# A change to a kernel

A Trainium2 kernel in raw Bass. Each change is traced through the code before it is run; then its result is given, and at the end why.

## The inputs

From the reference program:

~~~python
D_MODEL = 1024
BATCH = 1
SEQ = 1024
DEPTH = 2
DEC_BATCH = 8
DEC_SEQ = 8
PAST_LEN = 4096
PAGE_SIZE = 128
N_META = 16
W_A = D_MODEL // 4
W_B = D_MODEL // 4
W_C = D_MODEL // 2
D_MIX = W_A + W_B + W_C
H_A = 4
BW_A = W_A // H_A
CONV_W = 4
LRU_C = 8.0
HD_B = 64
H_B = W_B // HD_B
LORA_W = 32
LORA_A = 32
GN_EPS = 64e-5
H_C = 8
V_DIM = W_C // H_C
NOPE_DIM = 64
ROPE_DIM = 32
Q_RANK = D_MODEL // 4
KV_RANK = D_MODEL // 4
ROPE_THETA = 10000.0
Q_BLOCK = 128
ATTN_SCALE = (NOPE_DIM + ROPE_DIM) ** -0.5
DN_ALPHA = (2 * DEPTH) ** 0.25
DN_BETA = (8 * DEPTH) ** -0.25
_SEG = (W_A, W_A, W_B, W_B, Q_RANK, KV_RANK, ROPE_DIM, W_C)
D_IN = sum(_SEG)
SPLIT_IDX = tuple(int(i) for i in np.cumsum(_SEG)[:-1])
F32 = jnp.float32
NEG_INF = -1e30
kernel_name = 'hymba_rglru_rwkv7_mla_step'
~~~

The reference program's inputs, by name, type and shape:

~~~text
x_prompt: float32 [1, 1024, 1024]
x_sample: float32 [8, 8, 1024]
cache_ckv: float32 [2, 320, 128, 256]
cache_krope: float32 [2, 320, 128, 32]
state_conv: float32 [2, 8, 3, 256]
state_lru: float32 [2, 8, 256]
state_shift: float32 [2, 8, 256]
state_wkv: float32 [2, 8, 4, 64, 64]
page_table: int32 [8, 32]
meta_tokens: float32 [16, 1024]
w_in: float32 [2, 1024, 2080]
conv_w: float32 [2, 4, 256]
conv_b: float32 [2, 256]
lru_wr: float32 [2, 4, 64, 64]
lru_br: float32 [2, 256]
lru_wi: float32 [2, 4, 64, 64]
lru_bi: float32 [2, 256]
lru_lambda: float32 [2, 256]
rk_mix: float32 [2, 5, 256]
rk_wr: float32 [2, 256, 256]
rk_wk: float32 [2, 256, 256]
rk_wv: float32 [2, 256, 256]
rk_w0: float32 [2, 256]
rk_w1: float32 [2, 256, 32]
rk_w2: float32 [2, 32, 256]
rk_a0: float32 [2, 256]
rk_a1: float32 [2, 256, 32]
rk_a2: float32 [2, 32, 256]
rk_kk: float32 [2, 256]
rk_ka: float32 [2, 256]
rk_rk: float32 [2, 4, 64]
rk_gn_g: float32 [2, 256]
rk_gn_b: float32 [2, 256]
q_norm: float32 [2, 256]
kv_norm: float32 [2, 256]
w_uq: float32 [2, 256, 768]
w_uk: float32 [2, 256, 8, 64]
w_uv: float32 [2, 256, 8, 64]
w_out: float32 [2, 1024, 1024]
ln_g: float32 [2, 1024]
ln_b: float32 [2, 1024]
~~~

## The kernel

This version passes the check below. Parts that the changes do not touch are left out, as marked.

~~~python
from contextlib import ExitStack
import numpy as np
import concourse.bass as bass
from concourse import mybir
F32 = mybir.dt.float32
I32 = mybir.dt.int32
U32 = mybir.dt.uint32
ALU = mybir.AluOpType
ACT = mybir.ActivationFunctionType
AX = mybir.AxisListType.X
P = 128
DEPTH = 2
D = 1024
DK = D // P
N_META, SEQ = 16, 1024
TP = N_META + SEQ
NB, TS = 8, 8
NS = NB * TS
T = TP + NS
# ... lines 20 to 28 left out
H_C, NOPE, ROPE, VD = 8, 64, 32, 64
R = 256
PAGE, N_PAGES, N_POOL = 128, 32, 320
PAST = PAGE * N_PAGES
SCALE = (NOPE + ROPE) ** -0.5
ALPHA = (2 * DEPTH) ** 0.25
NEG = -1e30
# ... lines 36 to 41 left out
CH = 32
# ... lines 43 to 47 left out
for _n, _w in (("conv_w", 2 * CW), ("conv_b", 2), ("br", 2), ("bi", 2), ("lam", 2), ("mix", 10),
               ("qn", 2), ("kvn", 2)):
    PF[_n] = sum(w for _, w in PF.values()), _w
NPF = sum(w for _, w in PF.values())
PR = ["w0", "a0", "kk", "ka", "rk", "gn_g", "gn_b"]
C_ID, C_MD, C_ME, C_MS, C_MI, C_B32, C_ONE, C_GT, C_CAUS = range(9)
C_SQ = 9 * P
# ... lines 55 to 63 stand in the diff
    j = np.arange(P)[None, :]
    sq = [i == j,
          (i < j) & (i // 16 == j // 16),
          (i // 32 == j // 32) & (i // 16 < j // 16),
# ... lines 68 to 75 left out
    half = ROPE // 2
    inv = np.power(np.float32(10000.0), np.float32(-2.0) * np.arange(half, dtype=np.float32) / np.float32(ROPE))
    pos = np.concatenate([np.arange(TP), np.tile(PAST + np.arange(TS), NB)]).astype(np.float32)
    ang = (pos[None, :] * inv.astype(np.float32)[:, None]).astype(np.float32).astype(np.float64)
    cos, sin = np.cos(ang), np.sin(ang)
    c[64:96, C_ROPE:C_ROPE + T] = np.concatenate([cos, cos])
    c[96:128, C_ROPE:C_ROPE + T] = np.concatenate([-sin, sin])
# ... lines 83 to 90 stand in the diff
    return c
WORK = 31800
def carve(work, *shapes):
    at, out = 0, []
# ... lines 95 to 112 left out
def decoder(nc, consts, xT, x_tok, w_z, lru_w, pf, prow, lnrow, sconv, slru, sshift,
# ... lines 114 to 116 left out
    with ctx:
# ... lines 118 to 122 left out
        m.wuk, m.wukT, m.wuv, m.w_out, m.cache_ckv, m.cache_kr, m.pages_at = \
# ... lines 124 to 126 left out
        def sb(name, shape, dt=F32):
            return ctx.enter_context(nc.sbuf_tensor(name, shape, dt))
        m.layer_sems = []
        def sem(name, per_layer=True):
            s = ctx.enter_context(nc.semaphore(name))
            if per_layer:
                m.layer_sems.append(s.num)
            return s
        m.sem = sem
        m.psum = ctx.enter_context(nc.psum_tensor("psum", [P, 8, 512], F32))
        m.bank = [m.psum[:, i, :] for i in range(8)]
        m.const = sb("const_sb", [P, C_N])
        m.mixed = sb("mixed", [P, DK, T])
        m.ub = sb("ub", [P, 2, 1 + RROWS])
# ... lines 141 to 150 stand in the diff
        s_copy = sem("s_copy", False)
        xT_sb, = carve(m.work, (DK, T))
        with nc.Block() as block:
            @block.sync
            def _(sp):
                sp.dma_start(m.const[:, :], m.consts).then_inc(s_const, 16)
# ... lines 157 to 181 left out
def project_block(nc, m):
    sem, layer, const = m.sem, m.layer, m.const
# ... lines 184 to 209 left out
    mixed, ub, ckv, cq, kr = m.mixed, m.ub, m.ckv, m.cq, m.kr
# ... lines 211 to 215 left out
    one = const[:, C_ONE * P:(C_ONE + 1) * P]
# ... lines 217 to 221 left out
    with nc.Block() as block:
# ... lines 223 to 304 left out
        def _(act):
# ... lines 306 to 311 left out
            for job, i in Z_JOBS:
# ... lines 313 to 342 left out
                if job == "tanh":
                    act.wait_ge(s_c8, 6)
                    act.wait_ge(s_auxe, 12)
                    for b in range(2):
                        nc.scalar.activation(th[:, b, :], r_sb[:, b, :], ACT.Tanh,
                                             scale=c8[:, 1, b:b + 1]).then_inc(s_tanh, 1)
                if job == "exp":
                    act.wait_ge(s_tanh, 2)
                    for b in range(2):
                        nc.scalar.activation(r_sb[:, b, :], r_sb[:, b, :], ACT.Exp,
                                             scale=c8[:, 0, b:b + 1]).then_inc(s_exp, 1)
# ... lines 354 to 368 left out
            def link(ins):
                chain[0] += 1
                ins.then_inc(s_dve, 1)
                dve.wait_ge(s_dve, chain[0])
# ... lines 373 to 461 left out
def rwkv_block(nc, m):
    sem, layer, const = m.sem, m.layer, m.const
# ... lines 464 to 496 left out
    s_on = sem("s_on")
# ... lines 498 to 504 left out
     akv, wt, u, ob, stats, mv, on) = carve(
# ... lines 506 to 510 left out
    ident = const[:, 0:P]
    LOGD = 0.5 * float(np.exp(-0.5))
# ... lines 513 to 535 left out
    with nc.Block() as block:
# ... lines 537 to 546 left out
            def link(ins):
                chain[0] += 1
                ins.then_inc(s_pool, 1)
                pool.wait_ge(s_pool, chain[0])
# ... lines 551 to 607 left out
            def sums(t, _):
                pe.wait_ge(s_sg, t + 1)
                pe.wait_ge(s_rkve, t + 1)
                for i, c in enumerate((C_MI, C_MS, C_GT)):
                    nc.tensor.matmul(bank[6 + i // 2][:, (i % 2) * WA:(i % 2 + 1) * WA], sqc(c), logd,
                                     start=True, stop=True)
                for k in range(2):
                    last = nc.tensor.matmul(bank[7][:, WA + 4 * k:WA + 4 * k + 4], logd[:, k * P:(k + 1) * P],
                                            sqc(C_B32)[:, 0:P:CH], start=True, stop=True)
                last.then_inc(s_cum, 1)
# ... lines 618 to 650 left out
            def turn(t, hf):
                n = 2 * t + hf + 1
                pe.wait_ge(s_prode, n)
                if t >= 1:
                    pe.wait_ge(s_ev["wt"], 2 * t - 1 + hf)
                for p in range(2):
                    nc.tensor.transpose(bank[2 + hf][:, p * P:(p + 1) * P], ndt[:, hf, p, :], ident)
                for p in range(2):
                    last = nc.tensor.matmul(bank[2 + hf][:, 2 * P + p * HD:2 * P + (p + 1) * HD], akt[:, hf, p, :],
                                            v_sb[:, t % 3, head(hf, p)], start=True, stop=True)
                last.then_inc(s_pe["turn"], 1)
# ... lines 662 to 764 left out
        def _(act):
# ... lines 766 to 781 left out
            def sums(t, _):
                act.wait_ge(s_cum, t + 1)
                for i, (src, sign) in enumerate(((bank[6][:, 0:WA], -1.0), (bank[6][:, 0:WA], 1.0),
                                                 (bank[6][:, WA:2 * WA], -1.0), (bank[7][:, 0:WA], -1.0))):
                    nc.scalar.activation(dec[:, i, :], src, ACT.Exp, scale=sign * LOGD)
                nc.scalar.activation(pc[:, t % 3], bank[7][:, WA:WA + 8].rearrange("p (k c) -> p k c", k=2), ACT.Exp,
                                     scale=-LOGD).then_inc(s_p, 1)
# ... lines 789 to 791 left out
            def turn(t, hf):
                act.wait_ge(s_pe["turn"], 2 * t + hf + 1)
                nc.scalar.copy(nd[:, hf].rearrange("p a b -> p (a b)"), bank[2 + hf][:, 0:2 * P])
                nc.scalar.copy(akv[:, hf].rearrange("p a b -> p (a b)"), bank[2 + hf][:, 2 * P:3 * P]) \
                    .then_inc(s_ev["turn"], 1)
# ... lines 797 to 806 left out
        def _(dve):
            bank = m.bank
            chain, mark = [0], [0]
            def link(ins):
                chain[0] += 1
                ins.then_inc(s_dve, 1)
                dve.wait_ge(s_dve, chain[0])
# ... lines 814 to 874 left out
            def turn(t, hf):
                dve.wait_ge(s_prode, 2 * t + hf + 1)
                nc.vector.tensor_tensor(z[:, hf, 0, :].rearrange("p (a n) -> p a n", a=2), ndt[:, hf],
                                        halves(ident), ALU.add).then_inc(s_z0, 1)
            def factor(name, zi, turned, before):
                def stage(t, hf):
                    dve.wait_ge(before, 2 * t + hf + 1)
                    dve.wait_ge(s_pe[name], 2 * t + hf + 1)
                    at = 0
                    if turned is not None:
                        nc.vector.tensor_copy(turned[:, hf].rearrange("p a b -> p (a b)"), bank[2 + hf][:, 0:2 * P])
                        at = 2 * P
                    nc.vector.tensor_tensor(z[:, hf, zi + 1, :], z[:, hf, zi, :], bank[2 + hf][:, at:at + 2 * P],
                                            ALU.add).then_inc(s_ev[name], 1)
                return stage
            def wus(t, hf):
                dve.wait_ge(s_pe["wu"], 2 * t + hf + 1)
                nc.vector.tensor_tensor(wu[:, hf].rearrange("p a b -> p (a b)"), y[:, hf].rearrange("p a b -> p (a b)"),
                                        bank[2 + hf][:, 0:2 * P], ALU.add).then_inc(s_ev["wu"], 1)
            def read(t, c):
# ... lines 895 to 897 left out
                nc.vector.tensor_tensor(
                    u[rows].rearrange("p f (b j) -> p b f j", b=2),
                    m.psum[rows, 0:2, 0:P].rearrange("p b (f j) -> p b f j", f=2),
                    wu[rows, :, 1, :].rearrange("p f (b j) -> p b f j", b=2), ALU.add).then_inc(s_u, 1)
# ... lines 902 to 909 left out
            def norm(t, _):
                dve.wait_ge(s_o2, t + 1)
                if t >= 1:
                    dve.wait_ge(s_on, t)
# ... lines 914 to 921 left out
                nc.vector.tensor_scalar(mv[:, :, 2], mv[:, :, 1], GN_EPS, None, ALU.add).then_inc(s_var, 1)
# ... lines 923 to 926 left out
            def scale(t, _):
# ... lines 928 to 934 left out
                last.then_inc(s_on, 1)
# ... lines 936 to 955 left out
Q_TILES = [(t * P, min(P, TP - t * P)) for t in range(RT_P)]
PAIRS = H_C // 2
def prompt_block(nc, m):
    sem, layer, const = m.sem, m.layer, m.const
# ... lines 960 to 962 left out
    s_k = sem("s_k")
    s_ke = sem("s_ke")
    s_q = sem("s_q")
    s_qe = sem("s_qe")
# ... lines 967 to 972 stand in the diff
    s_max = sem("s_max")
    s_p = sem("s_p")
    s_pt = sem("s_pt")
# ... lines 976 to 981 left out
    wuq, wuk, wuv, wukT, val, kt, qt, pr, pT, o_sb, mx, sm, rt, rsum = carve(
        m.work, (2, H_C, P), (2, H_C * NOPE), (2, H_C * VD), (H_C, R), (RT_P, H_C * VD), (2, T), (2, T),
        (2, 9 * P), (2, 9 * P), (RT_P, H_C * VD), (2,), (4,), (NG, G), (3, 4))
    ident = const[:, 0:P]
    ckv, cq, kr = m.ckv, m.cq, m.kr
# ... lines 987 to 990 left out
    n_q = len(Q_TILES)
# ... lines 992 to 1003 left out
    def project(pe, h):
        if h >= 1:
            pe.wait_ge(s_p, n_q * h)
            pe.wait_ge(s_pte, per_head * h)
            pe.wait_ge(s_oe, n_q * h - 1)
# ... lines 1009 to 1024 left out
    def scores(pe, h, t):
# ... lines 1026 to 1031 left out
        if t == 0:
            pe.wait_ge(s_qle, h + 1)
# ... lines 1034 to 1041 left out
    def turn(pe, h, t):
        i = n_q * h + t
        lo, n = Q_TILES[t]
        pe.wait_ge(s_p, i + 1)
        at = group_at(h, t)
        for g in range(n_groups(t)):
            if at + g >= 2:
                pe.wait_ge(s_pte, at + g - 1)
            for c in range(4 * g, min(4 * g + 4, t + 1)):
                w = Q_TILES[c][1]
                last = nc.tensor.transpose(m.bank[4 + (at + g) % 2][0:w, (c % 4) * P:(c % 4) * P + n],
                                           pr[0:n, i % 2, c * P:c * P + w], ident[0:n, 0:n])
            last.then_inc(s_pt, 1)
    def weigh(pe, h, t):
        i = n_q * h + t
        lo, n = Q_TILES[t]
        at = group_at(h, t)
        if i >= 2:
            pe.wait_ge(s_oe, i - 1)
        out = m.bank[6 + i % 2][0:n, 0:VD]
        for c in range(t + 1):
            pe.wait_ge(s_pte, at + c // 4 + 1)
            w = Q_TILES[c][1]
            last = nc.tensor.matmul(out, pT[0:w, i % 2, c * P:c * P + n], val[0:w, c, h * VD:(h + 1) * VD],
                                    start=c == 0, stop=c == t)
        last.then_inc(s_o, 1)
    def maxima(dve, link, h, t):
        i = n_q * h + t
        lo, n = Q_TILES[t]
        dve.wait_ge(s_s, i + 1)
        diag = score_bank(i, lo // 512)[0:n, lo % 512:lo % 512 + n]
        link(nc.vector.tensor_tensor(diag, diag, const[0:n, C_CAUS * P:C_CAUS * P + n], ALU.add))
        if i >= 2:
            dve.wait_ge(s_p, i - 1)
        for b, (a, w) in enumerate(parts(t)):
            last = nc.vector.tensor_reduce(sm[0:n, b:b + 1], score_bank(i, b)[0:n, 0:w], AX, ALU.max)
        link(last)
        if t >= 4:
            link(nc.vector.tensor_reduce(sm[0:n, 0:1], sm[0:n, 0:len(parts(t))], AX, ALU.max))
        nc.vector.tensor_scalar(mx[0:n, i % 2:i % 2 + 1], sm[0:n, 0:1], -SCALE, None, ALU.mult).then_inc(s_max, 1)
    def take(dve, h, t):
        i = n_q * h + t
        lo, n = Q_TILES[t]
        for g in range(n_groups(t)):
            at = group_at(h, t) + g
            dve.wait_ge(s_pt, at + 1)
# ... lines 1088 to 1107 left out
    with nc.Block() as block:
        @block.sync
        def _(sp):
            sp.dma_start(wuv, m.wuv[layer]).then_inc(s_wt, 16)
# ... lines 1112 to 1117 stand in the diff
            for t, (lo, n) in enumerate(Q_TILES):
                if t >= 2:
                    pe.wait_ge(s_ve, t - 1)
                for k in range(2):
# ... lines 1122 to 1124 left out
            pe.wait_ge(s_ve, n_q)
# ... lines 1126 to 1137 left out
            for t, (lo, n) in enumerate(Q_TILES):
                pe.wait_ge(s_oe, n_q * (H_C - 1) + t + 1)
# ... lines 1140 to 1146 left out
        def _(act):
            for t, (lo, n) in enumerate(Q_TILES):
                act.wait_ge(s_v, t + 1)
                nc.scalar.copy(val[0:n, t, :], m.bank[6 + t % 2][0:n, :]).then_inc(s_ve, 1)
            for h in range(H_C):
                if h % 2 == 0:
                    act.wait_ge(s_k, h // 2 + 1)
                    for j in range(2):
                        for n in range(NG):
                            last = nc.scalar.copy(kt[0:NOPE, j, span(n)], k_bank[n][j * NOPE:(j + 1) * NOPE, 0:G])
                    last.then_inc(s_ke, 1)
                act.wait_ge(s_q, h + 1)
                for n in range(NG):
# ... lines 1160 to 1167 stand in the diff
                    act.wait_ge(s_max, i + 1)
                    if i >= 2:
                        act.wait_ge(s_pt, group_at(h, t) - (n_groups((t - 1) % n_q)))
                    for b, (a, w) in enumerate(parts(t)):
                        last = nc.scalar.activation(pr[0:n, i % 2, a:a + w], score_bank(i, b)[0:n, 0:w], ACT.Exp,
                                                    bias=mx[0:n, i % 2:i % 2 + 1], scale=SCALE,
                                                    accum_out=rsum[0:n, i % 3, b:b + 1])
                    last.then_inc(s_p, 1)
        @block.vector
        def _(dve):
            chain = [0]
            def link(ins):
                chain[0] += 1
                ins.then_inc(s_dve, 1)
                dve.wait_ge(s_dve, chain[0])
            for h in range(2):
                nc.vector.tensor_copy(kt[64:96, h, :], kr[64:96, :]).then_inc(s_krc, 1)
            for h in range(H_C):
                dve.wait_ge(s_q, h + 1)
                for n in range(NG):
                    rope = const[:, C_ROPE + n * G:C_ROPE + (n + 1) * G]
                    nc.vector.tensor_tensor(qt[64:96, h % 2, span(n)], q_bank[n][64:96, 0:G], rope[64:96], ALU.mult)
                    last = nc.vector.tensor_tensor(rt[64:96, n, :], q_bank[n][96:P, 0:G], rope[96:P], ALU.mult)
                link(last)
# ... lines 1192 to 1198 stand in the diff
                        maxima(dve, link, h, t + 1)
                    if t >= 1:
                        finish(dve, link, h, t - 1)
                    if t + 2 == n_q:
                        maxima(dve, link, h, t + 1)
                    take(dve, h, t)
                finish(dve, link, h, n_q - 1)
            for t, (lo, n) in enumerate(Q_TILES):
                dve.wait_ge(s_yt, t + 1)
# ... lines 1208 to 1382 stand in the diff
                j = 64 * (h % 2)
                for k in range(2):
                    last = nc.tensor.matmul(m.bank[h % 2][j:j + VD, 0:NS], wuv[:, k, h * VD:(h + 1) * VD],
                                            olat[:, k, h, :], start=k == 0, stop=k == 1)
# ... lines 1387 to 1412 stand in the diff
            def link(ins):
# ... lines 1414 to 1480 stand in the diff
    s_wo = [sem(f"s_wo{i}") for i in range(2)]
    s_ln = sem("s_ln")
    s_x = [sem(f"s_x{i}") for i in range(2)]
    s_y = sem("s_y")
# ... lines 1485 to 1497 left out
    ident = const[:, 0:P]
# ... lines 1499 to 1503 left out
    with nc.Block() as block:
# ... lines 1505 to 1520 left out
        def _(pe):
            def transposes(t):
                lo, n = TOK_TILES[t]
                pe.wait_ge(s_hn, t + 1)
                for half in range(2):
                    if t >= 2:
                        pe.wait_ge(s_tre, 2 * (t - 2) + half + 1)
                    for k in range(4):
                        b = 4 * half + k
                        last = nc.tensor.transpose(tb[t % 2][half][:, k * P:k * P + n],
                                                   h[0:n, t % 2, b * P:b * P + P], ident[0:n, 0:n])
                    last.then_inc(s_tr, 1)
            for t, (lo, n) in enumerate(TOK_TILES):
                if t >= 2:
                    pe.wait_ge(s_ye, t - 1)
                for half in range(2):
                    pe.wait_ge(s_wo[half], 16)
# ... lines 1538 to 1545 left out
        def _(act):
            for t, (lo, n) in enumerate(TOK_TILES):
                for half in range(2):
                    act.wait_ge(s_tr, 2 * t + half + 1)
# ... lines 1550 to 1553 left out
        def _(pool):
            for t, (lo, n) in enumerate(TOK_TILES):
                pool.wait_ge(s_var, t + 1)
                nc.gpsimd.tensor_tensor(mv[0:n, t % 2, 3:4], mv[0:n, t % 2, 2:3],
                                        const[0:n, C_EPS + 1:C_EPS + 2], ALU.pow).then_inc(s_rstd, 1)
# ... lines 1559 to 1564 left out
            def link(ins):
                chain[0] += 1
                ins.then_inc(s_dve, 1)
                dve.wait_ge(s_dve, chain[0])
# ... lines 1569 to 1592 left out
def kernel(**inputs):
# ... lines 1594 to 1608 left out
    ua, ga, ub, gb, cq, ckv, kr, gc = [_np.arange(a, b) for a, b in zip(seg[:-1], seg[1:])]
# ... lines 1610 to 1667 left out
    ckv = r["o_ckv"].transpose(0, 3, 2, 1).reshape(L, T, R)
# ... lines 1669 to 1679 left out
~~~

## The check

Each version is built for the chip and then run in the instruction-level simulator with its race detector on. The run must end, and the outputs must be finite and agree with the reference within bounds. A version can fail by a data race, a semaphore race, a deadlock, NaN or inf, wrong values, a read of memory that it has not written, or a refusal by the build. The simulator fills memory that was never written with NaN and refuses most reads of bytes that still belong to an earlier tile.

## Change 1, to the kernel above

~~~diff
--- before.py
+++ after.py
@@ -55,9 +55,9 @@
 C_ROPE = C_SQ
 C_ROW = C_ROPE + T
 C_NEW = C_ROW + RT
-C_EPS = C_NEW + NS
+C_EPS = C_NEW + 2 * TS
 C_N = C_EPS + 4
-KEYS = 4
+KEYS = 8
 def constants():
     c = np.zeros((P, C_N), np.float32)
     i = np.arange(P)[:, None]
@@ -83,8 +83,8 @@
     row = np.arange(RROWS)
     held = (row < TP) | ((row >= RS0) & ((row - RS0) % CH < TS))
     c[:, C_ROW:C_ROW + RT] = held.reshape(RT, P).T
-    t = np.arange(NS)[None, :] % TS
-    c[:, C_NEW:C_NEW + NS] = np.where((i < TS) & (i <= t), 0.0, NEG)
+    k = np.arange(2 * TS)[None, :]
+    c[:, C_NEW:C_NEW + 2 * TS] = np.where((k // TS == i // 64) & (k % TS <= i % TS), 0.0, NEG)
     c[:, C_EPS] = 1e-6
     c[:, C_EPS + 1] = -0.5
     c[:, C_EPS + 2] = np.arange(P) % (PAGE // KEYS)
@@ -141,10 +141,13 @@
         m.cq = sb("cq", [P, 2, T])
         m.ckv = sb("ckv", [P, 2, T])
         m.kr = sb("kr", [P, T])
-        m.qlat = sb("qlat", [P, 2, H_C, NS])
-        m.qr = sb("qr", [ROPE, H_C, NS])
+        m.qlat = sb("qlat", [P, 2, NB, NS])
+        m.qr = sb("qr", [ROPE, NB, NS])
         m.pfs = sb("pfs", [P, NPF])
         m.work = sb("work", [P, WORK])
+        m.qrep = m.work[:, WORK - 9 * H_C * NS:WORK - H_C * NS].rearrange(
+            "p (k c n) -> p k c n", k=2, c=P // CH)
+        m.qrr = m.work[:, WORK - H_C * NS:WORK]
         m.pages = sb("pages", [P, NB * N_PAGES // KEYS], U32)
         pages_in = sb("pages_in", [P, NB * N_PAGES // KEYS], I32)
         s_const = sem("s_const", False)
@@ -967,6 +970,8 @@
     s_qd = sem("s_qd")
     s_krc = sem("s_krc")
     s_ql = sem("s_ql")
+    s_qr = sem("s_qr")
+    m.s_qrep = sem("s_qrep")
     s_qle = sem("s_qle")
     s_s = sem("s_s")
     s_mask = sem("s_mask")
@@ -1112,6 +1117,15 @@
             sp.dma_start(wuk, m.wuk[layer]).then_inc(s_wt, 16)
             sp.dma_start(wuq, m.wuq[layer].rearrange("p k (h n) -> p k h n", h=H_C)).then_inc(s_wt, 16)
             sp.dma_start(wukT[0:NOPE], m.wukT[layer]).then_inc(s_wt, 16)
+            sp.wait_ge(s_qle, H_C)
+            for a in range(P // CH):
+                for c in range(P // CH):
+                    sp.dma_start(m.qrep[CH * a:CH * (a + 1), :, c],
+                                 m.qlat[CH * c:CH * (c + 1)].rearrange("p k b n -> p k (b n)")).then_inc(m.s_qrep, 16)
+            sp.wait_ge(s_qr, H_C)
+            for a in range(P // CH):
+                sp.dma_start(m.qrr[CH * a:CH * (a + 1)],
+                             m.qr[:, :, :].rearrange("p b n -> p (b n)")).then_inc(m.s_qrep, 16)
         @block.tensor
         def _(pe):
             pe.wait_ge(s_wt, N_W)
@@ -1160,8 +1174,8 @@
                     last = nc.scalar.copy(qt[0:NOPE, h % 2, span(n)], q_bank[n][0:NOPE, 0:G])
                 last.then_inc(s_qe, 1)
                 act.wait_ge(s_ql, h + 1)
-                nc.scalar.copy(m.qlat[:, :, h, :], m.bank[6 + n_q * h % 2][:, 0:2 * NS]
-                               .rearrange("p (k n) -> p k n", k=2)).then_inc(s_qle, 1)
+                nc.scalar.copy(m.qlat[:, :, :, h * TS:(h + 1) * TS], m.bank[6 + n_q * h % 2][:, 0:2 * NS]
+                               .rearrange("p (k b t) -> p k b t", k=2, b=NB)).then_inc(s_qle, 1)
                 for t in range(n_q):
                     i = n_q * h + t
                     lo, n = Q_TILES[t]
@@ -1192,7 +1206,8 @@
                 nc.vector.tensor_tensor(qt[64:96, h % 2, :], qt[64:96, h % 2, :],
                                         rt[64:96].rearrange("p n g -> p (n g)"), ALU.add).then_inc(s_qd, 1)
                 dve.wait_ge(s_qd, h + 1)
-                nc.vector.tensor_copy(m.qr[:, h, :], qt[64:96, h % 2, TP:T])
+                nc.vector.tensor_copy(m.qr[:, :, h * TS:(h + 1) * TS], qt[64:96, h % 2, TP:T]
+                                      .rearrange("p (b t) -> p b t", b=NB)).then_inc(s_qr, 1)
                 maxima(dve, link, h, 0)
                 for t in range(n_q):
                     if t + 2 < n_q:
@@ -1208,175 +1223,157 @@
                 y = m.mixed[:, 4:8, lo:lo + n]
                 nc.vector.tensor_tensor(y, y, m.bank[t % 2][:, :].rearrange("p (k n) -> p k n", k=4)[:, :, 0:n],
                                         ALU.mult).then_inc(s_yte, 1)
-PG = KEYS
-N_G = N_PAGES // PG
+NU = 4
+NW = N_PAGES // KEYS
+UNITS = NU * NW
+TURNS = []
+for _n in range(1, UNITS + 1):
+    TURNS += [("turn", _n - 1, 0), ("turn", _n - 1, 1)]
+    if _n >= 5 and (_n - 5) % NW == 0:
+        TURNS += [("final", (_n - 5) // NW, 0), ("final", (_n - 5) // NW, 1)]
+TURNS += [("final", NU - 1, 0), ("final", NU - 1, 1)]
+TURN_AT = {_j: _i for _i, _j in enumerate(TURNS)}
+SW = P // CH
 def sample_block(nc, m):
     sem, layer, const = m.sem, m.layer, m.const
     s_wv = sem("s_wv")
-    s_pg = [[sem(f"s_pg{i}{g}") for g in range(N_G // 2)] for i in range(2)]
-    s_kt = sem("s_kt")
-    s_kea = sem("s_kea")
-    s_ked = sem("s_ked")
-    s_ker = sem("s_ker")
-    s_sc = sem("s_sc")
-    s_sce = sem("s_sce")
-    s_m1 = sem("s_m1")
-    s_md = sem("s_md")
-    s_mb = sem("s_mb")
-    s_mbe = sem("s_mbe")
-    s_sub = sem("s_sub")
+    s_pg = [sem(f"s_pg{i}") for i in range(3)]
+    s_krl = sem("s_krl")
+    s_own = sem("s_own")
+    s_ownm = sem("s_ownm")
+    s_owne = sem("s_owne")
+    s_ownp = sem("s_ownp")
+    s_ownk = sem("s_ownk")
+    s_owno = sem("s_owno")
+    s_o0 = sem("s_o0")
+    s_kt = [sem(f"s_kt{i}") for i in range(2)]
+    s_sc = [sem(f"s_sc{i}") for i in range(2)]
+    s_max = sem("s_smax")
     s_e = sem("s_e")
-    s_sum = sem("s_sum")
-    s_l = sem("s_l")
-    s_li = sem("s_li")
-    s_ol = sem("s_ol")
-    s_ole = sem("s_ole")
+    s_al = sem("s_al")
+    s_tn = sem("s_tn")
+    s_tne = sem("s_tne")
+    s_pv = sem("s_pv")
+    s_up = sem("s_up")
+    s_on = sem("s_on4")
     s_yc = sem("s_yc")
     s_yce = sem("s_yce")
-    s_nk = sem("s_nk")
-    s_nke = sem("s_nke")
-    s_krl = sem("s_krl")
-    s_qrr = sem("s_qrr")
-    s_wd = sem("s_wd")
     s_dve = sem("s_dve4")
-    NK = N_PAGES + 1
-    pgc, pgr, st, ktc, ktr, wuv, newk, olat, m1, mdiag, mbc, ssum, linv, m2, krl, qrr = carve(
-        m.work, (2, N_G, PG * R), (2, N_G, PG * ROPE), (2, NK, NS), (2, 2 * PG, P), (2, P), (2, H_C * VD), (R,),
-        (2, H_C, NS), (NS,), (NS,), (2, NS), (NS,), (NS,), (2,), (NS,), (NB, PG * NS))
+    (pgc, pgr, kt, ktr, pr, pT, O, newk, pown, powT, wuv, olat, krl, negm, alpha, lsum, lrun, mx, linv) = carve(
+        m.work, (3, 2, KEYS * R), (3, 2, KEYS * ROPE), (2, 2, KEYS, P), (2, KEYS, CH), (2, KEYS * P),
+        (2, KEYS, P), (NU, R), (NU, R), (NU, 2 * TS), (NU, P), (2, H_C * VD), (2, H_C, NS), (NS,),
+        (NU + UNITS,), (UNITS,), (UNITS,), (NU,), (UNITS,), (NU,))
+    qrep, qrr = m.qrep, m.qrr
     ident = const[:, 0:P]
-    one = const[:, C_ONE * P:(C_ONE + 1) * P]
-    qlat, qr, ckv, kr = m.qlat, m.qr, m.ckv, m.kr
-    def q_of(b):
-        return slice(b * TS, (b + 1) * TS)
-    def transposes(pe, b, g):
-        i = N_G * b + g
-        pe.wait_ge(s_pg[b % 2][g // 2], 4 * 16 * (b // 2 + 1))
-        if i >= 2:
-            pe.wait_ge(s_kea, i - 1)
-            pe.wait_ge(s_ked, i - 1)
-            pe.wait_ge(s_ker, i - 1)
-        base = 3 * (i % 2)
-        for j in range(PG):
-            for k in range(2):
-                nc.tensor.transpose(m.bank[base + j // 2][:, (2 * (j % 2) + k) * P:(2 * (j % 2) + k + 1) * P],
-                                    pgc[:, b % 2, g, j * R + k * P:j * R + (k + 1) * P], ident)
-        last = nc.tensor.transpose(m.bank[base + 2][:, 0:P], pgr[:, b % 2, g, :], ident)
-        last.then_inc(s_kt, 1)
-    def scores(pe, b, g):
-        i = N_G * b + g
-        pe.wait_ge(s_kea, i + 1)
-        pe.wait_ge(s_ked, i + 1)
-        pe.wait_ge(s_ker, i + 1)
-        n = (N_G + 1) * b + g
-        if n >= 1:
-            pe.wait_ge(s_sce, n)
-        nc.tensor.matmul(m.bank[6][:, 0:PG * NS], ktr[:, i % 2, :], qrr[:, b, :], start=True, stop=False,
-                         skip_group_check=True)
-        for j in range(PG):
-            out = m.bank[6][:, j * NS:(j + 1) * NS]
-            for k in range(2):
-                last = nc.tensor.matmul(out, ktc[:, i % 2, 2 * j + k, :], qlat[:, k, :, q_of(b)], start=False,
-                                        stop=k == 1, skip_group_check=True)
-        last.then_inc(s_sc, 1)
-    def own_scores(pe, b):
-        n = (N_G + 1) * b + N_G
-        pe.wait_ge(s_sce, n)
-        for k in range(2):
-            nc.tensor.matmul(m.bank[6][0:TS, 0:NS], ckv[:, k, TP + b * TS:TP + (b + 1) * TS],
-                             qlat[:, k, :, q_of(b)], start=k == 0, stop=False)
-        nc.tensor.matmul(m.bank[6][0:TS, 0:NS], krl[0:ROPE, b * TS:(b + 1) * TS], qr[:, :, q_of(b)],
-                         start=False, stop=True).then_inc(s_sc, 1)
-    def turn_max(pe, b):
-        pe.wait_ge(s_m1, b + 1)
-        if b >= 1:
-            pe.wait_ge(s_ole, b)
-        nc.tensor.transpose(m.bank[7][0:NS, 0:P], m1, ident)
-        for k in range(2):
-            last = nc.tensor.transpose(m.bank[7][0:TS, P + k * P:P + (k + 1) * P],
-                                       ckv[:, k, TP + b * TS:TP + (b + 1) * TS], ident)
-        last.then_inc(s_nk, 1)
-    def spread_max(pe, b):
-        pe.wait_ge(s_md, b + 1)
-        pe.wait_ge(s_nke, b + 1)
-        nc.tensor.matmul(m.bank[7][:, 0:NS], one[0:NS, :], mdiag[0:NS, :], start=True, stop=True).then_inc(s_mb, 1)
-    def weigh(pe, b, g):
-        if g == 0:
-            pe.wait_ge(s_mbe, b + 1)
-            pe.wait_ge(s_e, b + 1)
-        for q in (g, g + 1):
-            for j in range(PG):
-                for k in range(2):
-                    last = nc.tensor.matmul(m.bank[7][:, k * NS:(k + 1) * NS],
-                                            pgc[:, b % 2, q, j * R + k * P:j * R + (k + 1) * P],
-                                            st[:, b % 2, PG * q + j, :], start=q == 0 and j == 0 and k == 0,
-                                            stop=False, skip_group_check=True)
-            last.then_inc(s_wd, 1)
-        if g + 2 < N_G:
-            return
-        for k in range(2):
-            nc.tensor.matmul(m.bank[7][:, k * NS:(k + 1) * NS], newk[0:TS, k * P:(k + 1) * P],
-                             st[0:TS, b % 2, N_PAGES, :], start=False, stop=True, skip_group_check=True)
-        pe.wait_ge(s_sum, b + 1)
-        nc.tensor.matmul(m.bank[7][:, 2 * NS:3 * NS], one, ssum, start=True, stop=True).then_inc(s_ol, 1)
-    def group_out(dve, b, g):
-        i = N_G * b + g
-        dve.wait_ge(s_kt, i + 1)
-        if i >= 2:
-            dve.wait_ge(s_sc, (N_G + 1) * ((i - 2) // N_G) + (i - 2) % N_G + 1)
-        base = 3 * (i % 2)
-        nc.vector.tensor_copy(ktc[:, i % 2, 4:8, :], m.bank[base + 1][:, :].rearrange("p (k n) -> p k n", k=4)) \
-            .then_inc(s_ked, 1)
-    def scores_out(dve, b, g):
-        n = (N_G + 1) * b + g
-        dve.wait_ge(s_sc, n + 1)
-        if g == 0 and b >= 2:
-            dve.wait_ge(s_ol, b - 1)
-        nc.vector.tensor_copy(st[:, b % 2, PG * g:PG * (g + 1), :],
-                              m.bank[6][:, 0:PG * NS].rearrange("p (k n) -> p k n", k=PG)).then_inc(s_sce, 1)
+    qlat = m.qlat[:, :, :, :].rearrange("p k b n -> p k (b n)")
+    qr = m.qr[:, :, :].rearrange("p b n -> p (b n)")
+    ckv, kr = m.ckv, m.kr
+    def tokens(u):
+        return slice(TP + 2 * TS * u, TP + 2 * TS * (u + 1))
+    def before(n):
+        return negm[:, n // NW:n // NW + 1] if n % NW == 0 else negm[:, NU + n - 1:NU + n]
     with nc.Block() as block:
         @block.sync
         def _(sp):
             sp.dma_start(wuv, m.wuv[layer]).then_inc(s_wv, 16)
         @block.gpsimd
         def _(pool):
-            for b in range(NB):
-                for g in range(N_G):
-                    if b >= 2:
-                        pool.wait_ge(s_wd, N_G * (b - 2) + g + 1)
-                    n = N_G * b + g
-                    at = bass.IndirectOffsetOnAxis(m.pages[:, n:n + 1], 0)
-                    pool.indirect_dma_start(pgc[:, b % 2, g, :], None, m.cache_ckv, at).then_inc(s_pg[b % 2][g // 2], 16)
-                    pool.indirect_dma_start(pgr[:, b % 2, g, :], None, m.cache_kr, at).then_inc(s_pg[b % 2][g // 2], 16)
-            for i in range(2):
-                for g in range(N_G // 2):
-                    pool.wait_ge(s_pg[i][g], 4 * 16 * NB // 2)
-            nums = [s.num for half in s_pg for s in half]
+            for n in range(UNITS):
+                if n >= 3:
+                    pool.wait_ge(s_pv, n - 2)
+                for s in range(2):
+                    col = (2 * (n // NW) + s) * NW + n % NW
+                    at = bass.IndirectOffsetOnAxis(m.pages[:, col:col + 1], 0)
+                    pool.indirect_dma_start(pgc[:, n % 3, s, :], None, m.cache_ckv, at).then_inc(s_pg[n % 3], 16)
+                    pool.indirect_dma_start(pgr[:, n % 3, s, :], None, m.cache_kr, at).then_inc(s_pg[n % 3], 16)
+            for i in range(3):
+                pool.wait_ge(s_pg[i], 64 * len(range(i, UNITS, 3)))
+            nums = [s.num for s in s_pg]
             pool.dma_reset(range(min(nums), max(nums) + 1))
         @block.tensor
         def _(pe):
-            transposes(pe, 0, 0)
             pe.wait_ge(s_krl, 1)
-            pe.wait_ge(s_qrr, PG + 1)
-            for b in range(NB):
-                for g in range(N_G):
-                    i = N_G * b + g
-                    if i + 1 < N_G * NB:
-                        transposes(pe, (i + 1) // N_G, (i + 1) % N_G)
-                    scores(pe, b, g)
-                    if b >= 1:
-                        if g == 0:
-                            turn_max(pe, b - 1)
-                        if g == 1:
-                            spread_max(pe, b - 1)
-                        if g >= N_G // 2:
-                            weigh(pe, b - 1, 2 * g - N_G)
-                own_scores(pe, b)
-            turn_max(pe, NB - 1)
-            spread_max(pe, NB - 1)
-            for g in range(0, N_G, 2):
-                weigh(pe, NB - 1, g)
+            for u in range(NU):
+                own = m.bank[0][:, u * 2 * TS:(u + 1) * 2 * TS]
+                for k in range(2):
+                    nc.tensor.matmul(own, qlat[:, k, P * u:P * (u + 1)], ckv[:, k, tokens(u)], start=k == 0, stop=False)
+                last = nc.tensor.matmul(own, qr[:, P * u:P * (u + 1)], krl[0:ROPE, 2 * TS * u:2 * TS * (u + 1)],
+                                        start=False, stop=True)
+            last.then_inc(s_own, 1)
+            for u in range(NU):
+                for k in range(2):
+                    last = nc.tensor.transpose(
+                        m.bank[4 + u // 2][0:2 * TS, (u % 2) * R + k * P:(u % 2) * R + (k + 1) * P],
+                        ckv[:, k, tokens(u)], ident)
+            last.then_inc(s_ownk, 1)
+            pe.wait_ge(s_owne, NU)
+            for u in range(NU):
+                last = nc.tensor.transpose(m.bank[2][0:2 * TS, u * P:(u + 1) * P], pown[:, u, :], ident)
+            last.then_inc(s_ownp, 1)
+            pe.wait_ge(s_ownk, 3)
+            for u in range(NU):
+                last = nc.tensor.matmul(m.bank[6 + u // 2][:, (u % 2) * R:(u % 2 + 1) * R], powT[0:2 * TS, u, :],
+                                        newk[0:2 * TS, u, :], start=True, stop=True)
+            last.then_inc(s_owno, 1)
+            def scores(n):
+                for half in range(2):
+                    pe.wait_ge(s_kt[half], n + 1)
+                    if half == 0:
+                        if n >= 1:
+                            pe.wait_ge(s_e, n)
+                        for a in range(SW):
+                            for s in range(2):
+                                r, b = slice(CH * a, CH * (a + 1)), 2 * (n // NW) + s
+                                nc.tensor.matmul(m.bank[a][64 * s:64 * s + 64, 0:KEYS * CH],
+                                                 qrr[r, b * NS:(b + 1) * NS], ktr[r, s].rearrange("p j n -> p (j n)"),
+                                                 start=True, stop=False)
+                    for c in range(SW):
+                        for a in range(SW):
+                            for s in range(2):
+                                r, b = slice(CH * a, CH * (a + 1)), 2 * (n // NW) + s
+                                last = nc.tensor.matmul(m.bank[a][64 * s:64 * s + 64, 0:KEYS * CH],
+                                                        qrep[r, half, c, b * NS:(b + 1) * NS], kt[r, half, s, :, CH * c:CH * (c + 1)],
+                                                        start=False, stop=half == 1 and c == SW - 1)
+                    last.then_inc(s_sc[half], 1)
+            def turn(n):
+                pe.wait_ge(s_e, n + 1)
+                for h in range(2):
+                    at = TURN_AT["turn", n, h]
+                    if at >= 2:
+                        pe.wait_ge(s_tne, at - 1)
+                    for j in range(4):
+                        last = nc.tensor.transpose(m.bank[4 + h][:, j * P:(j + 1) * P],
+                                                   pr[:, n % 2, (4 * h + j) * P:(4 * h + j + 1) * P], ident)
+                    last.then_inc(s_tn, 1)
+            def final(u):
+                pe.wait_ge(s_on, u + 1)
+                for k in range(2):
+                    pe.wait_ge(s_tne, TURN_AT["final", u, k] - 1)
+                    nc.tensor.transpose(m.bank[4 + k][:, 0:P], O[:, u, k * P:(k + 1) * P], ident).then_inc(s_tn, 1)
+            def weigh(n):
+                if n >= 2:
+                    pe.wait_ge(s_up, n - 1)
+                for j in range(KEYS):
+                    if j % 4 == 0:
+                        pe.wait_ge(s_tne, TURN_AT["turn", n, j // 4] + 1)
+                    for s in range(2):
+                        last = nc.tensor.matmul(m.bank[6 + n % 2][64 * s:64 * s + 64, 0:R],
+                                                pT[:, n % 2, j, 64 * s:64 * s + 64],
+                                                pgc[:, n % 3, s, j * R:(j + 1) * R], start=j == 0, stop=j == KEYS - 1)
+                last.then_inc(s_pv, 1)
+            pe.wait_ge(s_o0, 2)
+            pe.wait_ge(m.s_qrep, 16 * 20)
+            scores(0)
+            for n in range(1, UNITS + 1):
+                turn(n - 1)
+                if n < UNITS:
+                    scores(n)
+                if n >= 5 and (n - 5) % NW == 0:
+                    final((n - 5) // NW)
+                weigh(n - 1)
+            final(NU - 1)
             pe.wait_ge(s_wv, 16)
-            pe.wait_ge(s_ole, NB)
+            pe.wait_ge(s_tne, len(TURNS))
             for h in range(H_C):
                 if h >= 2:
                     pe.wait_ge(s_yce, h - 1)
@@ -1387,26 +1384,50 @@
                 last.then_inc(s_yc, 1)
         @block.scalar
         def _(act):
-            def spread_out(b):
-                act.wait_ge(s_mb, b + 1)
-                nc.scalar.copy(mbc[:, b % 2, :], m.bank[7][:, 0:NS]).then_inc(s_mbe, 1)
-            def probabilities(b):
-                act.wait_ge(s_sub, b + 1)
-                nc.scalar.activation(st[:, b % 2, :, :], st[:, b % 2, :, :], ACT.Exp, scale=SCALE).then_inc(s_e, 1)
-            for i in range(N_G * NB):
-                act.wait_ge(s_kt, i + 1)
-                if i >= 2:
-                    act.wait_ge(s_sc, (N_G + 1) * ((i - 2) // N_G) + (i - 2) % N_G + 1)
-                base = 3 * (i % 2)
-                nc.scalar.copy(ktc[:, i % 2, 0:4, :], m.bank[base][:, :].rearrange("p (k n) -> p k n", k=4)) \
-                    .then_inc(s_kea, 1)
-                nc.scalar.copy(ktr[:, i % 2, :], m.bank[base + 2][:, 0:P]).then_inc(s_ker, 1)
-                if i % N_G == 2 and i >= N_G:
-                    spread_out(i // N_G - 1)
-                if i % N_G == 4 and i >= N_G:
-                    probabilities(i // N_G - 1)
-            spread_out(NB - 1)
-            probabilities(NB - 1)
+            act.wait_ge(s_ownk, 1)
+            for i in range(2):
+                nc.scalar.copy(newk[0:2 * TS, 2 * i:2 * i + 2, :].rearrange("p u r -> p (u r)"),
+                               m.bank[4 + i][0:2 * TS, :]).then_inc(s_ownk, 1)
+            act.wait_ge(s_ownm, 2)
+            for u in range(NU):
+                nc.scalar.activation(pown[:, u, :], pown[:, u, :], ACT.Exp, bias=negm[:, u:u + 1], scale=SCALE,
+                                     accum_out=lrun[:, u:u + 1]).then_inc(s_owne, 1)
+            act.wait_ge(s_ownp, 1)
+            nc.scalar.copy(powT[0:2 * TS, :, :].rearrange("p u n -> p (u n)"), m.bank[2][0:2 * TS, :]).then_inc(s_ownk, 1)
+            act.wait_ge(s_owno, 1)
+            for i in range(2):
+                nc.scalar.copy(O[:, 2 * i:2 * i + 2, :].rearrange("p u r -> p (u r)"), m.bank[6 + i]).then_inc(s_o0, 1)
+            def exps(n):
+                act.wait_ge(s_max, n + 1)
+                if n >= 2:
+                    act.wait_ge(s_tn, TURN_AT["turn", n - 2, 1] + 1)
+                neg = negm[:, NU + n:NU + n + 1]
+                nc.scalar.activation(pr[:, n % 2, :].rearrange("p (j a n) -> p a j n", j=KEYS, a=SW),
+                                     m.psum[:, 0:SW, 0:KEYS * CH].rearrange("p a (j n) -> p a j n", j=KEYS), ACT.Exp,
+                                     bias=neg, scale=SCALE, accum_out=lsum[:, n:n + 1]).then_inc(s_e, 1)
+                nc.scalar.activation(alpha[:, n:n + 1], before(n), ACT.Exp, bias=neg, scale=-1.0).then_inc(s_al, 1)
+            def turned(n):
+                for h in range(2):
+                    act.wait_ge(s_tn, TURN_AT["turn", n, h] + 1)
+                    if n >= 2:
+                        act.wait_ge(s_pv, n - 1)
+                    nc.scalar.copy(pT[:, n % 2, 4 * h:4 * h + 4, :].rearrange("p j n -> p (j n)"),
+                                   m.bank[4 + h]).then_inc(s_tne, 1)
+            def final(u):
+                for k in range(2):
+                    act.wait_ge(s_tn, TURN_AT["final", u, k] + 1)
+                    for s in range(2):
+                        last = nc.scalar.copy(olat[:, k, :, (2 * u + s) * TS:(2 * u + s + 1) * TS],
+                                              m.bank[4 + k][:, 64 * s:64 * s + 64].rearrange("p (h t) -> p h t", h=H_C))
+                    last.then_inc(s_tne, 1)
+            exps(0)
+            for n in range(1, UNITS + 1):
+                turned(n - 1)
+                if n >= 5 and (n - 5) % NW == 0:
+                    final((n - 5) // NW)
+                if n < UNITS:
+                    exps(n)
+            final(NU - 1)
         @block.vector
         def _(dve):
             chain = [0]
@@ -1414,67 +1435,65 @@
                 chain[0] += 1
                 ins.then_inc(s_dve, 1)
                 dve.wait_ge(s_dve, chain[0])
-            def by_query(x):
-                return x.rearrange("p g q -> p q g")
-            def maxima(b):
-                n = (N_G + 1) * b + N_G
-                dve.wait_ge(s_sc, n + 1)
-                own = st[:, b % 2, N_PAGES, :]
-                link(nc.vector.tensor_copy(own, const[:, C_NEW:C_NEW + NS]))
-                nc.vector.tensor_tensor(own[0:TS], m.bank[6][0:TS, 0:NS], own[0:TS], ALU.add).then_inc(s_sce, 1)
-                dve.wait_ge(s_sce, n + 1)
-                nc.vector.tensor_reduce(m1, by_query(st[:, b % 2]), AX, ALU.max).then_inc(s_m1, 1)
-            def diagonal(b):
-                dve.wait_ge(s_nk, b + 1)
-                link(nc.vector.tensor_reduce(m2[0:NS, 0:1], m.bank[7][0:NS, 0:P], AX, ALU.max))
-                nc.vector.tensor_scalar(mdiag[0:NS, :], ident[0:NS, 0:NS], m2[0:NS, 0:1], None,
-                                        ALU.mult).then_inc(s_md, 1)
-                nc.vector.tensor_copy(newk[0:TS, :], m.bank[7][0:TS, P:3 * P]).then_inc(s_nke, 1)
-            def subtract(b):
-                dve.wait_ge(s_mbe, b + 1)
-                nc.vector.tensor_tensor(st[:, b % 2], st[:, b % 2],
-                                        mbc[:, b % 2:b % 2 + 1, :].to_broadcast([P, NK, NS]),
-                                        ALU.subtract).then_inc(s_sub, 1)
-            def sums(b):
-                dve.wait_ge(s_e, b + 1)
-                nc.vector.tensor_reduce(ssum, by_query(st[:, b % 2]), AX, ALU.add).then_inc(s_sum, 1)
-            def latents(b):
-                dve.wait_ge(s_ol, b + 1)
-                link(nc.vector.reciprocal(linv, m.bank[7][:, 2 * NS:3 * NS]))
-                nc.vector.tensor_tensor(olat[:, :, :, q_of(b)], m.bank[7][:, 0:2 * NS]
-                                        .rearrange("p (k h t) -> p k h t", k=2, h=H_C),
-                                        linv.rearrange("p (o h t) -> p o h t", o=1, h=H_C)
-                                        .to_broadcast([P, 2, H_C, TS]), ALU.mult).then_inc(s_ole, 1)
             nc.vector.tensor_copy(krl[0:ROPE, :], kr[64:96, TP:T]).then_inc(s_krl, 1)
-            nc.vector.memset(qrr, 0.0).then_inc(s_qrr, 1)
-            dve.wait_ge(s_qrr, 1)
-            for j in range(PG):
-                nc.vector.tensor_copy(qrr[j * ROPE:(j + 1) * ROPE, :, j * NS:(j + 1) * NS]
-                                      .rearrange("p b (h t) -> p b h t", h=H_C),
-                                      qr[:, :, :].rearrange("p h (b t) -> p b h t", b=NB)).then_inc(s_qrr, 1)
-            group_out(dve, 0, 0)
-            for b in range(NB):
-                for g in range(N_G):
-                    i = N_G * b + g
-                    if i + 1 < N_G * NB:
-                        group_out(dve, (i + 1) // N_G, (i + 1) % N_G)
-                    scores_out(dve, b, g)
-                    if b >= 1:
-                        step = {0: diagonal, 2: subtract, 4: sums, 7: latents}.get(g)
-                        if step:
-                            step(b - 1)
-                maxima(b)
-            diagonal(NB - 1)
-            subtract(NB - 1)
-            sums(NB - 1)
-            latents(NB - 1)
+            def turn_keys(n, half):
+                if half == 0:
+                    dve.wait_ge(s_pg[n % 3], 64 * (n // 3 + 1))
+                if n >= 1:
+                    dve.wait_ge(s_sc[half], n)
+                for s in range(2):
+                    last = nc.vector.transpose(kt[:, half, s],
+                                               pgc[:, n % 3, s, :].rearrange("p (j k n) -> p j k n", j=KEYS, k=2)
+                                               [:, :, half, :])
+                if half == 0:
+                    last = nc.vector.transpose(ktr.rearrange("p s j n -> p (s j n)"),
+                                               pgr[:, n % 3].rearrange("p s n -> p (s n)"))
+                last.then_inc(s_kt[half], 1)
+            def maxima(n):
+                dve.wait_ge(s_sc[1], n + 1)
+                link(nc.vector.tensor_reduce(mx[:, n:n + 1], m.psum[:, 0:SW, 0:KEYS * CH], mybir.AxisListType.XY, ALU.max))
+                nc.vector.scalar_tensor_tensor(negm[:, NU + n:NU + n + 1], mx[:, n:n + 1], -SCALE, before(n),
+                                               ALU.mult, ALU.min).then_inc(s_max, 1)
+            def update(n):
+                u = n // NW
+                dve.wait_ge(s_pv, n + 1)
+                dve.wait_ge(s_al, n + 1)
+                if n == 0:
+                    dve.wait_ge(s_o0, 2)
+                nc.vector.scalar_tensor_tensor(O[:, u, :], O[:, u, :], alpha[:, n:n + 1], m.bank[6 + n % 2][:, 0:R],
+                                               ALU.mult, ALU.add).then_inc(s_up, 1)
+                link(nc.vector.scalar_tensor_tensor(lrun[:, u:u + 1], lrun[:, u:u + 1], alpha[:, n:n + 1],
+                                                    lsum[:, n:n + 1], ALU.mult, ALU.add))
+                if n % NW == NW - 1:
+                    link(nc.vector.reciprocal(linv[:, u:u + 1], lrun[:, u:u + 1]))
+                    dve.wait_ge(s_up, n + 1)
+                    nc.vector.tensor_scalar(O[:, u, :], O[:, u, :], linv[:, u:u + 1], None, ALU.mult).then_inc(s_on, 1)
+            dve.wait_ge(s_own, 1)
+            link(nc.vector.tensor_tensor(pown, m.bank[0][:, 0:NS].rearrange("p (u n) -> p u n", u=NU),
+                                         const[:, C_NEW:C_NEW + 2 * TS].rearrange("p (o n) -> p o n", o=1)
+                                         .to_broadcast([P, NU, 2 * TS]), ALU.add))
+            nc.vector.tensor_reduce(mx[:, 0:NU], pown, AX, ALU.max).then_inc(s_ownm, 1)
+            dve.wait_ge(s_ownm, 1)
+            nc.vector.tensor_scalar(negm[:, 0:NU], mx[:, 0:NU], -SCALE, None, ALU.mult).then_inc(s_ownm, 1)
+            dve.wait_ge(s_ownm, 2)
+            turn_keys(0, 0)
+            turn_keys(0, 1)
+            for n in range(UNITS):
+                if n + 1 < UNITS:
+                    turn_keys(n + 1, 0)
+                maxima(n)
+                if n + 1 < UNITS:
+                    turn_keys(n + 1, 1)
+                if n >= 1:
+                    update(n - 1)
+            update(UNITS - 1)
             for h in range(H_C):
                 dve.wait_ge(s_yc, h + 1)
                 j = 64 * (h % 2)
                 y = m.mixed[j:j + VD, 4 + h // 2, TP:T]
                 nc.vector.tensor_tensor(y, y, m.bank[h % 2][j:j + VD, 0:NS], ALU.mult).then_inc(s_yce, 1)
-            dve.wait_ge(s_pg[1][N_G // 2 - 1], 4 * 16 * NB // 2)
-            nc.vector.tensor_scalar(m.pages[:, :], m.pages[:, :], float(N_POOL * PAGE // PG), None, ALU.add)
+            dve.wait_ge(s_pg[(UNITS - 1) % 3], 64 * len(range((UNITS - 1) % 3, UNITS, 3)))
+            nc.vector.tensor_scalar(m.pages[:, :], m.pages[:, :], float(N_POOL * PAGE // KEYS), None, ALU.add)
 TOK_TILES = [(t * P, min(P, T - t * P)) for t in range(-(-T // P))]
 def output_block(nc, m):
     sem, layer, const = m.sem, m.layer, m.const
~~~

### Trace

**Step 1. The hunks, in order.**
- Constants: `KEYS` goes from 4 to 8, `C_NEW` narrows from 64 to 16 columns, and the mask is rebuilt per 64-partition half.
- `decoder`: `m.qlat` and `m.qr` are re-laid as (b, h·t). `m.qrep` and `m.qrr` become fixed views at the end of `m.work`.
- `prompt_block`: new `s_qr` and `m.s_qrep`. SP gains 16 + 4 DMAs that fill `qrep` and `qrr`. The `qlat` and `qr` copies use the new layout.
- `sample_block`: rewritten as 16 units with a running softmax, VectorE 32×32 transposes, row-tiled score matmuls into banks 0–3, turns in banks 4–5, outputs in banks 6–7, a new `carve` list and new semaphores.

**Step 2. Where the fixed views lie, and the prompt block.** With `H_C * NS` = 512 and `WORK = 31800`, `qrep` covers columns 31800 − 4608 = 27192 up to 31288, and `qrr` covers 31288 to 31800. Do the prompt block's own tiles reach 27192? Its carve, which starts at `at, out = 0, []`, is 2048 + 1024 + 1024 + 2048 + 4608 + 2208 + 2208 + 2304 + 2304 + 4608 + 2 + 4 + 1104 + 12 = 25506, taking `RT_P` = 9 and NG·G = T = 1104. That ends below 27192, so the SP writes are clear of it.

**Step 3. The same sum for `sample_block`.** Running ends, in floats per partition:
- `pgc` 3·2·2048 = 12288
- `pgr` 1536 → 13824
- `kt` 4096 → 17920
- `ktr` 512 → 18432
- `pr` 2048 → 20480
- `pT` 2048 → 22528
- `O` 1024 → 23552
- `newk` 1024 → 24576
- `pown` 64 → 24640
- `powT` 512 → 25152
- `wuv` 1024 → 26176
- `olat` 1024 → 27200
- `krl` 64 → 27264
- `negm` 20 → 27284
- `alpha` 16 → 27300
- `lsum` 16 → 27316
- `lrun` 4 → 27320
- `mx` 16 → 27336
- `linv` 4 → 27340

In bytes the carve ends at 109360, while `qrep` starts at 108768. The carve passes the start of `qrep` by 148 floats, or 592 bytes. A bound check against `WORK` itself could not notice, since 27340 < 31800. The middle of `carve` is left out, but the printed start is offset 0 and the shapes are plain.

**Step 4. Which part of `qrep` is hit.** `qrep` is (k=2, c=4, n=512), so offsets 0–147 belong to k=0, c=0, n=0..147, the queries of b=0, b=1 and the first 20 of b=2. In those offsets, `olat`'s last 8 columns are 0–7, `krl` 8–71 (partitions 0–31), `negm` 72–91, `alpha` 92–107, `lsum` 108–123, `lrun` 124–127, `mx` 128–143 and `linv` 144–147.

**Step 5. Are the overlapping accesses ordered?** VectorE's first instruction is `nc.vector.tensor_copy(krl[0:ROPE, :], kr[64:96, TP:T])`, with no wait on `m.s_qrep`. The DMA with a=0, c=0 writes partitions 0–31 of the same columns. The only printed wait for it is TensorE's `pe.wait_ge(m.s_qrep, 16 * 20)`, which comes after `s_o0`, long after `krl`. The Trainium skill's DMA page says the ordering available is the completion semaphore at its full count. What the end of a `Block` waits for is not printed, so this pair alone is not certain.

**Step 6. A pair that needs no unseen line.** ScalarE's `exps(0)` issues the Exp with `.then_inc(s_e, 1)` and then `nc.scalar.activation(alpha[:, 0:1], ...).then_inc(s_al, 1)`, which writes column offset 92 on all 128 partitions. TensorE reaches `scores(1)` after `pe.wait_ge(s_kt[0], 2)` and `pe.wait_ge(s_e, 1)`, then reads `qrep[r, 0, 0, 64:128]` for s=1 (b=1), which includes offset 92.

Nothing before that read waits on `s_al`. Its one waiter is `dve.wait_ge(s_al, n + 1)` in `update`. Could `s_tne` order it? ScalarE issues `turned(0)` after `alpha`, but `turn(0)` uses TURN_AT 0 and 1 and waits for no `s_tne`. `s_kt[0]` = 2 comes from `turn_keys(1, 0)`, ordered after `s_sc[0]`, not after `alpha`. So the write of `alpha[:, 0]` and the read in `scores(1)` are unordered on the same bytes: a data race.

**Step 7. Further pairs of this kind.** In its n=1 trip VectorE's `update(0)` writes `lrun[:, 0:1]` at offset 124. It waits on `s_pv` and `s_al`, and TensorE's `scores(2)` reads that column (b=1) after only `s_kt[0]` and `s_e`. `turn_keys(2, 0)` precedes `update(0)`, and `s_e` = 2 follows `maxima(1)`, also before `update(0)`. This pair too is unordered. Even if the timing were harmless, `krl` and `negm` values would stand in for query latents of b=0 and b=1, so the scores would be wrong as well.

**Step 8. Remaining places: layout.** `kt` block (a, c) transposed holds keys 32a+i on columns and feature 32c+f on partitions 32a+f. The `qrep` copy places `qlat[32c+f]` at row group a, so the contraction matches. `ktr` does the same for 32 rope features. Each row group writes its own bank a, which respects the rule that different row tiles do not access the same PSUM bank at the same time. The two s halves use different quadrants.

**Step 9. Remaining places: counts and slots.** DMA total 16·20 = 320 equals 16 + 4 DMAs. Per slot each unit adds 64, matching `64 * (n // 3 + 1)`. Refill of slot n%3 waits `s_pv` at n−2, which is unit n−3 finished. For `final(0)` at n=5, `s_on` = 1 comes from `update(3)` in VectorE's n=4 trip, which needs `s_pv` = 4 from TensorE's n=4 trip, so there is no cycle. TURNS puts final 0 after turn 4, as TensorE and ScalarE both issue it.

**Step 10. Remaining places: own tokens.** Bank 2's transposes are read by ScalarE before `s_ownk` = 3, which TensorE awaits before any score. Banks 6–7 are drained under `s_o0` ≥ 2. `alpha` = exp(neg − before) has the right sign. These close.

**Step 11. Weighing.** The operand forms seen offer no plain refusal at build. The overlap of the carve with `qrep` is fixed arithmetic, and the `alpha` write against the `scores(1)` read is unordered on every schedule. An earlier race, `krl` against the query DMA, is possible. Wrong values would follow, but they are judged only after the run. The forecast is a data race.

Verdict before the run: it fails with a data race (chance of passing: 4 in 100).

### Result

The version failed with a data race.

~~~text
RaceCondition: Single-core race (core 0)
WRITE(work) without proper synchronization with prior op WRITE(work) that updates s_qrep to 16, but this WRITE only waited on s_qrep >= 0. The prior op is SDMA packets on HWDGE queue of SP (qSPDynamicHW) engines 0,1,2,3,4,5,6,7,8,9,10,11,12,13,14,15 (#32 on engine 0).
Prior Instruction I-5590 :  SP DMACopy wait:S[s_qle]>=8 out=[dt.float32@work_set+27192:[[31800, 32], [2048, 2], [1, 512]]] in=[dt.float32@qlat_set:[[1024, 32], [512, 2], [1, 512]]] queue=qSPDynamicHW mode=Copy oob_is_err=True cce_op=AluOpType.bypass single_packet=False ant_dge_precooked=False  update:S[s_qrep]+=16
Current Instruction I-11338 : DVE TensorCopy out=[dt.float32@work_set+27200:[[31800, 32], [1, 64]]] in=[dt.float32@kr_set+71696:[[1104, 32], [1, 64]]]  update:S[s_krl]++1
~~~

## Trying a fix

Steps 3 to 5 found it: `krl` at 27200, written by I-11338, lies in the 27192 query DMA's range of I-5590. `olat` can share `newk`, dead before `final`. Separately, step 10 miscounts: `powT` brings `s_ownk` to 4, yet its reader waits for 3.

~~~diff
--- before.py
+++ after.py
@@ -1260,8 +1260,9 @@
     s_yce = sem("s_yce")
     s_dve = sem("s_dve4")
-    (pgc, pgr, kt, ktr, pr, pT, O, newk, pown, powT, wuv, olat, krl, negm, alpha, lsum, lrun, mx, linv) = carve(
+    (pgc, pgr, kt, ktr, pr, pT, O, newk, pown, powT, wuv, krl, negm, alpha, lsum, lrun, mx, linv) = carve(
         m.work, (3, 2, KEYS * R), (3, 2, KEYS * ROPE), (2, 2, KEYS, P), (2, KEYS, CH), (2, KEYS * P),
-        (2, KEYS, P), (NU, R), (NU, R), (NU, 2 * TS), (NU, P), (2, H_C * VD), (2, H_C, NS), (NS,),
+        (2, KEYS, P), (NU, R), (NU, R), (NU, 2 * TS), (NU, P), (2, H_C * VD), (NS,),
         (NU + UNITS,), (UNITS,), (UNITS,), (NU,), (UNITS,), (NU,))
+    olat = newk.rearrange("p u r -> p (u r)").rearrange("p (k h n) -> p k h n", k=2, h=H_C)
     qrep, qrr = m.qrep, m.qrr
     ident = const[:, 0:P]
@@ -1311,5 +1312,5 @@
                 last = nc.tensor.transpose(m.bank[2][0:2 * TS, u * P:(u + 1) * P], pown[:, u, :], ident)
             last.then_inc(s_ownp, 1)
-            pe.wait_ge(s_ownk, 3)
+            pe.wait_ge(s_ownk, 4)
             for u in range(NU):
                 last = nc.tensor.matmul(m.bank[6 + u // 2][:, (u % 2) * R:(u % 2 + 1) * R], powT[0:2 * TS, u, :],
~~~

The carve now ends at 26316, below 27192, so nothing overlaps the query copies. Both aliases hold 1024 floats; ScalarE waits for `s_owno`, after the last `newk` read, before `final` writes `olat`. Four `s_ownk` increments are available without a cycle: one from TensorE, three from ScalarE. The remaining risk is a fault that the early stop hid in the rewritten block, such as an operand form, an order or a value. Chance of passing: 77 in 100.

The patched version passed the check.

The pass confirms both hunks together: the overlap is gone and the full check ends clean. The patch cures the fault and adds no wait beyond the fourth `s_ownk` count that the code needs. It gives up separate storage: `olat` can be written only once `newk` is dead, as `s_owno` ensures. The wait for 4 was not tested alone and rests on the count. The patched version was not run on a chip.

## Why change 1 failed

The rule is in the message: two writes of the same bytes need an order, and the Trainium skill's DMA page makes the full completion count the ordering available for a DMA. Before the change, `qrr` was one of the block's own carved tiles, so no view fixed at the end of `m.work` had to outlive a carve.

The second fault has the same kind of rule: a wait on a shared semaphore has to count up to the increment of the write that its reader needs. Two `newk` copies and the transposes already make 3, so the wait for 3 did not cover `powT`.

A chip would be harmed too (not run): whichever of the reported writes lands last, the code later puts `negm` and `alpha` over query latents that `scores` reads.

The trace in hindsight. The forecast of a data race was right. Step 3's sum decided it. Step 5 found the reported pair but held it "not certain", because what the end of a `Block` waits for is not printed; the message settles that nothing ordered it.

Step 10 is false where it says "Bank 2's transposes are read by ScalarE before `s_ownk` = 3": the `powT` copy, which reads them, brings the count to 4. The trace so missed a second fault, which no run showed by itself; the patched version waits for 4.

The further pairs of steps 6 and 7 are sound by the printed waits, though no run reported them; the patched version's carve has neither.

To carry over. When a fixed view at the end of a work buffer outlives a block, add up the next block's carve against the view's start, not the buffer's size. When several producers share one semaphore and their increments come in a fixed order, count the increments up to the one that a reader needs.
